# A change to a kernel

A Trainium2 kernel in raw Bass. Each change is traced through the code before it is run; then its result is given, and at the end why.

## The inputs

From the reference program:

~~~python
D_MODEL = 1024
BATCH = 1
SEQ = 512
DEPTH = 1
SSM_HEADS = 16
SSM_HEAD_DIM = 64
SSM_WIDTH = SSM_HEADS * SSM_HEAD_DIM
SSM_GROUPS = 2
SSM_STATE = 128
CONV_WIDTH = 4
CHUNK = 128
CONV_DIM = SSM_WIDTH + 2 * SSM_GROUPS * SSM_STATE
ATT_HEADS = 16
ATT_HEAD_DIM = 64
ATT_WIDTH = ATT_HEADS * ATT_HEAD_DIM
Q_BLOCK = 128
MIX_WIDTH = SSM_WIDTH + ATT_WIDTH
D_FF = 4 * D_MODEL
SPLITS = [SSM_WIDTH,
          SSM_WIDTH + CONV_DIM,
          SSM_WIDTH + CONV_DIM + SSM_HEADS,
          SSM_WIDTH + CONV_DIM + SSM_HEADS + ATT_WIDTH,
          SSM_WIDTH + CONV_DIM + SSM_HEADS + 2 * ATT_WIDTH,
          SSM_WIDTH + CONV_DIM + SSM_HEADS + 3 * ATT_WIDTH]
IN_COLS = SPLITS[-1] + ATT_HEADS
DEEPNORM_ALPHA = (2.0 * DEPTH) ** 0.25
DEEPNORM_BETA = (8.0 * DEPTH) ** -0.25
LN_EPS = 1e-5
RMS_EPS = 1e-5
HEAD_DIM = 64
N_Q_HEADS = 8
N_KV_HEADS = 2
Q_REP = N_Q_HEADS // N_KV_HEADS
ATTN_WIDTH = N_Q_HEADS * HEAD_DIM
KV_WIDTH = N_KV_HEADS * HEAD_DIM
WINDOW = 128
def setup_inputs(seed=0):
    out = dict(first_inputs(seed))
    for name, value in second_inputs(seed + 1).items():
        if name != "x":
            out[name + "_2"] = value
    return out
def setup_inputs(seed=0):
    import zlib
    import numpy as np
    out = dict(_drawn_inputs(seed))
    spreads = {}
    factors = {'conv_b': 6.241,
     'ln1_b': 2.981,
     'ln2_b': 3.117,
     'b_in_2': 3.012,
     'sinks_2': 50.595,
     'ln_v_g_2': 5.92,
     'ln_v_b_2': 25.869,
     'b_spatial_2': 4.199,
     'b_router_2': 3.664,
     'b_gate_2': 8.0,
     'b_up_2': 8.0,
     'b_down_2': 6.376,
     'ln2_b_2': 2.851,
     'b_out_2': 2.905}
    for name, (base, spread) in spreads.items():
        noise = np.random.default_rng([zlib.crc32(name.encode()), seed]).standard_normal(out[name].shape)
        drawn = base * np.exp(spread * noise) if base else spread * noise
        out[name] = __import__('jax').numpy.asarray(drawn.astype(out[name].dtype))
    for name, factor in factors.items():
        out[name] = (out[name] * factor).astype(out[name].dtype)
    return out
~~~

## The kernel

This version passes the check below. Parts that the changes do not touch are left out, as marked.

~~~python
from contextlib import ExitStack
import concourse.bass as bass
from concourse import mybir
F32 = mybir.dt.float32
BF16 = mybir.dt.bfloat16
I32 = mybir.dt.int32
U32 = mybir.dt.uint32
ALU = mybir.AluOpType
ACT = mybir.ActivationFunctionType
AX_X = mybir.AxisListType.X
P = 128
D = 1024
S = 512
T = S // P
KB = D // P
HALF = 512
SSM_HEADS = 16
HEAD = 64
# ... lines 19 to 26 left out
C_Z, C_XBC, C_DT, C_Q, C_F = 0, 1024, 2560, 2576, 5648
ALPHA = 2.0 ** 0.25
EPS = 1e-5
NEG = -1e30
EXPERTS = 32
TOP_K = 4
CAP = 128
MAX_SLOTS = S * TOP_K // CAP + EXPERTS - 1
LIST = MAX_SLOTS + 1
SLOT = 4096
# ... lines 37 to 39 left out
def rows_of(w, r0, nb, c0, nc_):
    return w[r0:r0 + nb * P, c0:c0 + nc_].rearrange("(k p) n -> p k n", p=P)
def plan_weights(A):
    w_ada, w_in, w_out = A["w_ada"][0], A["w_in"][0], A["w_out"][0]
    plan = []
    for q in range(4):
        plan.append((("ada1", q), 2048, [(0, 2 * 2048, rows_of(w_ada, 2 * q * P, 2, 0, 2048))]))
    cols = [("xbc", 0), ("xbc", 1), ("xbc", 2), ("z", 0), ("z", 1)]
    gates = 0
    for kind, n in cols:
        c0 = (C_XBC if kind == "xbc" else C_Z) + HALF * n
        plan.append(((kind, n), HALF, [(0, KB * HALF, rows_of(w_in, 0, KB, c0, HALF))]))
        for _ in range(2 if gates < KB else 0):
            plan.append((("ada2", gates), 4096, [(0, 4096, rows_of(w_ada, gates * P, 1, 2048, 4096))]))
            gates += 1
    for j in range(ATT_HEADS // 2):
        plan.append((("qkv", j), P, [(m * KB * P, KB * P, rows_of(w_in, 0, KB, C_Q + m * D + j * P, P))
                                     for m in range(3)]))
    for q in range(4):
        plan.append((("out", q), D, [(0, SLOT, rows_of(w_out, q * HALF, 4, 0, D))]))
    for g, kind in ((0, 0), (1, 0), (0, 1), (2, 0), (1, 1), (3, 0), (2, 1), (3, 1)):
        for h in range(2 if kind == 0 else 0):
            plan.append((("up", g, h), HALF, [(0, SLOT, rows_of(A["w_ff_in"][0], 0, KB, g * D + h * HALF, HALF))]))
        for h in range(2 if kind == 1 else 0):
            plan.append((("down", g, h), D, [(0, SLOT, rows_of(A["w_ff_out"][0], g * D + h * HALF, 4, 0, D))]))
# ... lines 65 to 72 stand in the diff
class Weights:
    def __init__(self, nc, ctx, A):
        self.plan = plan_weights(A)
        self.index = {c[0]: n for n, c in enumerate(self.plan)}
        self.ring = ctx.enter_context(nc.sbuf_tensor("weight_ring", [P, RING * SLOT], F32))
        self.landed = [ctx.enter_context(nc.semaphore(f"weights_landed{i}")) for i in range(RING)]
        self.used = ctx.enter_context(nc.semaphore("weights_used"))
        self.value, count = [], [0] * RING
        for n, (_, _, parts) in enumerate(self.plan):
            count[n % RING] += 16 * len(parts)
            self.value.append(count[n % RING])
        self.final = count
    def view(self, key):
        n = self.index[key]
        row = self.plan[n][1]
        size = sum(x[1] for x in self.plan[n][2])
        at = (n % RING) * SLOT
        return self.ring[:, at:at + size].rearrange("p (k n) -> p k n", n=row)
    def wait(self, pe, key):
        n = self.index[key]
        pe.wait_ge(self.landed[n % RING], self.value[n])
    def load(self, sp, keys):
        for key in keys:
            n = self.index[key]
            if n >= RING:
                sp.wait_ge(self.used, n - RING + 1)
            at = (n % RING) * SLOT
            for off, size, src in self.plan[n][2]:
                dst = self.ring[:, at + off:at + off + size].rearrange("p (k n) -> p k n", n=src.shape[-1])
                sp.dma_start(dst, src).then_inc(self.landed[n % RING], 16)
    def upto(self, sp, stop):
        keys = [c[0] for c in self.plan[self.sent:stop]]
# ... lines 105 to 107 left out
def chain(eng, sem):
    count = [0]
    def step(ins):
        count[0] += 1
        ins.then_inc(sem, 1)
        eng.wait_ge(sem, count[0])
    return step
def bc_mid(ap, n):
    return ap.unsqueeze(1).to_broadcast([ap.shape[0], n, ap.shape[-1]])
def bc_last(ap, n):
    return ap.unsqueeze(2).to_broadcast([ap.shape[0], ap.shape[-1], n])
# ... lines 119 to 121 left out
def stage_prepare(nc, A, G):
    with ExitStack() as ctx:
        def sb(name, shape, dt=F32):
            return ctx.enter_context(nc.sbuf_tensor(name, shape, dt))
        sem = G.sem
# ... lines 127 to 136 left out
        ps = G.ps
# ... lines 138 to 143 left out
        def _(pool):
            nc.gpsimd.memset(G.ident[:], 0.0).then_inc(consts, 1)
            nc.gpsimd.memset(G.tri[:], 1.0).then_inc(consts, 1)
# ... lines 147 to 157 left out
            keep(G.ident, ALU.not_equal, 0, -1, 1, 1.0).then_inc(ident_ok, 1)
            keep(G.ident_bf, ALU.not_equal, 0, -1, 1, 1.0).then_inc(ident_ok, 1)
            keep(G.tri, ALU.is_ge, 0, 1, -1, 0.0).then_inc(ident_ok, 1)
# ... lines 161 to 164 left out
            keep(halves, ALU.is_ge, 0, 1, -HEAD, 0.0).then_inc(consts, 1)
            pool.wait_ge(consts, 10)
            keep(halves, ALU.is_ge, HEAD - 1, -1, HEAD, 0.0).then_inc(ident_ok, 1)
        @block.scalar
        def _(act):
# ... lines 170 to 190 left out
            act.dma_start(G.w_dtf[:, :, 0:16], rows_of(wi, 0, KB, C_DT, 16)).then_inc(G.dtf_in, 16)
            act.dma_start(G.w_dtf[:, :, 16:32], rows_of(wi, 0, KB, C_F, 16)).then_inc(G.dtf_in, 16)
            for n, name in enumerate(("dt_bias", "f_bias", "a_log")):
                act.dma_start(G.head_rows[:, 16 * n:16 * n + 16],
                              A[name][0:1, :].to_broadcast([P, 16])).then_inc(G.dtf_in, 16)
# ... lines 196 to 203 left out
        def _(pe):
            pe.wait_ge(params_in, 16 * 11)
            pe.wait_ge(ident_ok, 8)
            nc.tensor.transpose(ps[:, 0, 0:R_ALL], prow[:], G.ident[0:R_ALL, 0:R_ALL]).then_inc(pcol_t, 1)
# ... lines 208 to 254 left out
def stage_streams(nc, A, G):
    with ExitStack() as ctx:
        def sb(name, shape, dt=F32):
            return ctx.enter_context(nc.sbuf_tensor(name, shape, dt))
        sem = G.sem
        ps = G.ps
# ... lines 261 to 279 left out
        diff_ok, rows_ok, g_rows, g_all, gcols, gstep = (sem(x) for x in (
# ... lines 281 to 292 left out
        def _(pool):
# ... lines 294 to 297 left out
            for m, c0 in ((0, 2 * D), (1, 5 * D)):
                pool.dma_start(bg[:, m, :], A["b_ada"][0:1, c0:c0 + D].to_broadcast([P, D])).then_inc(G.gate_bias_in, 16)
# ... lines 300 to 337 left out
        def _(pe):
# ... lines 339 to 344 left out
            def gate_chunk(k):
                G.W.wait(pe, ("ada2", k))
                w = G.W.view(("ada2", k))
                for b in range(2):
                    for j in range(4):
                        c0 = b * 2048 + j * HALF
# ... lines 351 to 366 left out
            for c, key in enumerate([("xbc", 0), ("xbc", 1), ("xbc", 2), ("z", 0), ("z", 1)]):
                G.W.wait(pe, key)
# ... lines 369 to 392 left out
        def _(dve):
# ... lines 394 to 413 left out
            nc.vector.tensor_tensor(G.av[:], v[:], bc_mid(mul[:], T), ALU.mult).then_inc(av_ok, 1)
            def sums():
# ... lines 416 to 420 left out
                nc.vector.tensor_tensor(G.decays[:, 64:128], G.decays[:, 0:64], G.acs[:], ALU.subtract).then_inc(diff_ok, 1)
# ... lines 422 to 440 left out
            for i in range(4):
                at = slice(4 * i, 4 * i + 4)
                nc.vector.scalar_tensor_tensor(out=G.mod2[:, at], in0=ps[:, 4 + i, 128 + 4 * i:132 + 4 * i],
                                               scalar=float(i // 2), in1=G.pcol[:, R_SH2 + 4 * i:R_SH2 + 4 * i + 4],
                                               op0=ALU.add, op1=ALU.add).then_inc(gstep, 1)
def stage_mixer(nc, A, G):
# ... lines 447 to 450 left out
    with ExitStack() as ctx:
        def sb(name, shape, dt=F32):
            return ctx.enter_context(nc.sbuf_tensor(name, shape, dt))
        sem = G.sem
        ps = G.ps
# ... lines 456 to 479 left out
        def _(sp):
            sp.wait_ge(G.sums_out, 32)
            for j in range(PAIRS):
# ... lines 483 to 486 left out
                sp.dma_start(acsb[:], G.sums_dram[8 * g:8 * g + 8, c * P:(c + 1) * P].unsqueeze(0)
                             .to_broadcast([P, 8, P])).then_inc(acs_in, 16)
                if j:
                    sp.wait_ge(q["logits_read"], UNITS * j)
                sp.dma_start(nb[:], G.sums_dram[16 + 2 * j:18 + 2 * j, :].unsqueeze(0)
                             .to_broadcast([P, 2, S])).then_inc(nb_in, 16)
# ... lines 493 to 514 left out
        def _(act):
# ... lines 516 to 546 left out
            def values_read(jj):
                act.wait_ge(q["pv_done"], jj + 1)
                nc.scalar.copy(G.mixT[:, 8 + jj, :], ps[:, B_PV, :]).then_inc(q["pv_read"], 1)
# ... lines 550 to 575 left out
        def _(pe):
# ... lines 577 to 611 left out
            def turn(U):
# ... lines 613 to 616 left out
                if U % UNITS == 1 and jj:
                    pe.wait_ge(q["pv_read"], jj)
# ... lines 619 to 621 left out
            def values(jj):
                pe.wait_ge(q["pt_copied"], UNITS * (jj + 1))
                if jj >= 1:
                    pe.wait_ge(q["pv_read"], jj)
# ... lines 626 to 698 left out
        def _(dve):
# ... lines 700 to 714 left out
            def inverse(U):
                dve.wait_ge(q["exp_done"], U + 1)
                n = ((U % UNITS) // 2 + 1) * P
                nc.vector.reciprocal(st[:, 2, U % 4:U % 4 + 1], st[:, 1, U % 4:U % 4 + 1]).then_inc(q["rinv_ready"], 1)
# ... lines 719 to 731 left out
            def ssm_in(n):
# ... lines 733 to 738 left out
                nc.vector.tensor_tensor(xc[:], ps[:, B_X, :].rearrange("p (h w) -> p h w", w=HEAD),
                                        bc_last(G.dt[:, c, 8 * g:8 * g + 8], HEAD), ALU.mult).then_inc(q["xc_ready"], 1)
                dve.wait_ge(acs_in, 16 * (n + 1))
                nc.vector.tensor_tensor(dm[:], acsb[:], bc_last(G.acs[:, heads], P),
                                        ALU.subtract).then_inc(q["dm_sub"], 1)
# ... lines 744 to 799 left out
class Norm:
    def __init__(self, nc, ctx, G, name, gain, shift):
        def sem(x):
            return G.sem(f"{name}_{x}")
        self.nc, self.G, self.gain, self.shift = nc, G, gain, shift
        self.u_ok, self.var_ok, self.root_ok = sem("u_ok"), sem("var_ok"), sem("root_ok")
        self.normed, self.step, self.gain_in = sem("normed"), sem("step"), sem("gain_in")
# ... lines 807 to 810 left out
        self.chain = None
    def load(self, eng):
        eng.dma_start(self.gb[:, 0, :], self.gain.to_broadcast([P, D])).then_inc(self.gain_in, 16)
        eng.dma_start(self.gb[:, 1, :], self.shift.to_broadcast([P, D])).then_inc(self.gain_in, 16)
    def moments(self, dve, t):
# ... lines 816 to 822 left out
        nc.vector.tensor_scalar(self.mv[:, t, 2:3], self.mv[:, t, 1:2], EPS, None, ALU.add).then_inc(self.var_ok, 1)
    def root(self, act, t):
        act.wait_ge(self.var_ok, t + 1)
        self.nc.scalar.activation(self.mv[:, t, 2:3], self.mv[:, t, 2:3], ACT.Sqrt).then_inc(self.root_ok, 1)
# ... lines 827 to 840 left out
def stage_out(nc, A, G):
    with ExitStack() as ctx:
        def sb(name, shape, dt=F32):
            return ctx.enter_context(nc.sbuf_tensor(name, shape, dt))
        sem = G.sem
        ps = G.ps
# ... lines 847 to 866 left out
        def _(act):
            for b in range(MB):
                if b >= 2:
                    act.wait_ge(ss_done, b - 1)
                nc.scalar.activation(sq[:, b % 2, :], G.mixT[:, b, :], ACT.Square).then_inc(sq_ok, 1)
            for m in range(2):
                act.wait_ge(ss_read, m + 1)
                nc.scalar.activation(rr[:, m, :], rr[:, m, :], ACT.Sqrt).then_inc(rt_ok, 1)
# ... lines 875 to 908 left out
        def _(dve):
            for m in range(2):
                dve.wait_ge(ss_done, KB * (m + 1))
                nc.vector.tensor_scalar(rr[:, m, :], ps[:, 6 + m, :], 1.0 / D, EPS, ALU.mult, ALU.add).then_inc(ss_read, 1)
            for m in range(2):
                dve.wait_ge(rt_ok, m + 1)
                nc.vector.reciprocal(rr[:, m, :], rr[:, m, :]).then_inc(r_ok, 1)
# ... lines 916 to 935 left out
def stage_ffn(nc, A, G):
    with ExitStack() as ctx:
        def sb(name, shape, dt=F32):
            return ctx.enter_context(nc.sbuf_tensor(name, shape, dt))
        sem = G.sem
        ps = G.ps
# ... lines 942 to 951 left out
        def _(sp):
            ln.load(sp)
            G.W.upto(sp, G.W.index[("q2",)] + RING)
            sp.wait_ge(G.y_zeroed, 16 * (MAX_SLOTS - EXPERTS))
# ... lines 956 to 1048 left out
def stage_second(nc, A, G):
    NB = 2 * T
    with ExitStack() as ctx:
        def sb(name, shape, dt=F32):
            return ctx.enter_context(nc.sbuf_tensor(name, shape, dt))
        sem = G.sem
        ps = G.ps
# ... lines 1056 to 1058 left out
        u = sb("u2", [P, T, HALF])
        g = sb("g2", [P, T, HALF])
        gx = sb("g2_sq", [P, T, HALF])
# ... lines 1062 to 1066 left out
        wsp = sb("w_spatial", [P, 8, P])
        wspT = sb("w_spatial_T", [P, 8, P])
        bsp_rows = sb("b_spatial_rows", [8, P])
        bsp = sb("b_spatial_cols", [P, 8])
        tb = sb("token_bias", [P, 1152])
        lnr = sb("gate_norm_rows", [P, 2, HALF])
        gs = sb("gate_stats", [P, 4, 32])
        b_out = sb("b_out_row", [P, D])
        names = ("params fm_done q_ok k_ok v_ok tm_done tm_read gelu_ok lg_done max_ok neg_ok exp_ok esink_ok sum_ok rinv_ok "
                 "p_ok pt_done pt_read pv_done pv_read wt_done wt_ok gstep gsq_ok groot_ok gn_mid gn_mid2 gn_ok sg_done sg_ok "
                 "sgT_done sgT_ok y_done y_read turned h_ok sm_step out_b").split()
        q = {x: sem("s2_" + x) for x in names}
        ln = Norm(nc, ctx, G, "ln1b", A["ln1_g_2"][0:1, :], A["ln1_b_2"][0:1, :])
        block = ctx.enter_context(nc.Block())
        @block.sync
        def _(sp):
            w = [(sinks[:], A["sinks_2"][0:1, :].to_broadcast([P, Q_HEADS])),
                 (tb[:], A["b_in_2"][0:1, 640:1792].to_broadcast([P, 1152])),
                 (wsp[:], A["w_spatial_2"][0].rearrange("g t s -> t g s")),
                 (bsp_rows[:], A["b_spatial_2"][0]),
                 (lnr[:, 0, :], A["ln_v_g_2"][0:1, :].to_broadcast([P, HALF])),
                 (lnr[:, 1, :], A["ln_v_b_2"][0:1, :].to_broadcast([P, HALF])),
                 (b_out[:], A["b_out_2"][0:1, :].to_broadcast([P, D]))]
            for dst, src in w:
# ... lines 1091 to 1096 stand in the diff
        @block.gpsimd
        def _(pool):
            pool.wait_ge(q["params"], 16 * 7)
            for n in range(NB):
                blk = n // 2
                lo = 0 if blk else P
# ... lines 1103 to 1119 stand in the diff
                act.wait_ge(q["neg_ok"], n + 1)
                if n:
                    act.wait_ge(q["pt_done"], n)
                for h in range(4):
                    x = nc.scalar.activation(pr[:, h, lo:], ps[:, 2 + h // 2, (h % 2) * 256 + lo:(h % 2) * 256 + 256],
# ... lines 1125 to 1139 stand in the diff
            for t in range(T):
                ln.root(act, t)
            for k in range(0, KB, 2):
                act.wait_ge(q["turned"], KB)
                nc.scalar.copy(G.hT[:, k, :], ps[:, k, :]).then_inc(q["h_ok"], 1)
        @block.tensor
        def _(pe):
            G.W.wait(pe, ("q2",))
            w = G.W.view(("q2",))
            for j in range(4):
                for k in range(KB):
                    for a in range(2):
                        m = nc.tensor.matmul(ps[HEAD * a:HEAD * a + HEAD, j, :], w[:, k, 256 * a + HEAD * j:256 * a + HEAD * (j + 1)],
# ... lines 1153 to 1162 left out
                for k in range(KB):
                    m = nc.tensor.matmul(ps[:, 5, t * P:(t + 1) * P], G.hT[:, k, t * P:(t + 1) * P], w[:, k, P:2 * P],
                                         start=(k == 0), stop=(k == KB - 1))
            m.then_inc(q["fm_done"], 1)
# ... lines 1167 to 1173 stand in the diff
                if n >= 2:
                    pe.wait_ge(q["tm_read"], n - 1)
                for k in range(KB):
                    m = nc.tensor.matmul(ps[:, n % 2, :], G.hT[:, k, t * P:(t + 1) * P], w[:, k, :],
# ... lines 1178 to 1182 left out
            def logits(n):
                blk, kv = n // 2, n % 2
                if n:
                    pe.wait_ge(q["exp_ok"], n)
                r = slice(HEAD * kv, HEAD * kv + HEAD)
# ... lines 1188 to 1194 left out
                        nc.tensor.matmul(out[:, P:], query, kT[r, 0:P], start=True, stop=False)
                    m = nc.tensor.matmul(out[:, P:], G.ident_bf[:], G.causal_bf[:], start=False, stop=True)
                m.then_inc(q["lg_done"], 1)
            def turn(n):
# ... lines 1199 to 1204 stand in the diff
                                                pr[:, h, b * P:(b + 1) * P], G.ident[:])
                m.then_inc(q["pt_done"], 1)
            def values(n):
                blk, kv = n // 2, n % 2
                pe.wait_ge(q["pt_read"], n + 1)
                if n:
                    pe.wait_ge(q["pv_read"], n)
                for h in range(4):
                    out = ps[HEAD * (h % 2):HEAD * (h % 2) + HEAD, 6, (h // 2) * P:(h // 2 + 1) * P]
                    first = 0 if blk else 1
                    for b in range(first, 2):
# ... lines 1216 to 1221 stand in the diff
            for n in range(NB):
                logits(n)
# ... lines 1224 to 1235 stand in the diff
                m.then_inc(q["sg_done"], 1)
            pe.wait_ge(q["sg_ok"], 8)
            for b in range(4):
                for t in range(T):
                    m = nc.tensor.transpose(ps[:, 4 + b, t * P:(t + 1) * P], u[:, t, b * P:(b + 1) * P], G.ident[:])
                m.then_inc(q["sgT_done"], 1)
            pe.wait_ge(q["sgT_ok"], 4)
            for h in range(2):
                G.W.wait(pe, ("out2", h))
            for t in range(T):
                for h in range(2):
                    for k in range(KB):
                        w = G.W.view(("out2", k // 4))
                        m = nc.tensor.matmul(ps[:, 2 * t + h, :], mixT[:, k, t * P:(t + 1) * P],
                                             w[:, k % 4, h * HALF:(h + 1) * HALF], start=(k == 0), stop=(k == KB - 1))
                m.then_inc(q["y_done"], 1)
            pe.wait_ge(q["y_read"], T)
            for t in range(T):
                pe.wait_ge(ln.ready, t + 1)
                for k in range(KB):
                    m = nc.tensor.transpose(ps[:, k, t * P:(t + 1) * P], G.X[:, t, k * P:(k + 1) * P], G.ident[:])
# ... lines 1257 to 1259 left out
        def _(dve):
            for j in range(4):
                dve.wait_ge(q["fm_done"], j + 1)
                nc.vector.tensor_scalar(qT[:, j, :], ps[:, j, :], G.pcol[:, R_B2 + j:R_B2 + j + 1], HEAD ** -0.5,
# ... lines 1264 to 1267 left out
            dve.wait_ge(q["params"], 16 * 7)
            nc.vector.tensor_tensor(vt[:], ps[:, 5, :].rearrange("p (t n) -> p t n", n=P), bc_mid(tb[:, 0:P], T),
                                    ALU.add).then_inc(q["v_ok"], 1)
            def softmax(n):
# ... lines 1272 to 1275 left out
                dve.wait_ge(q["lg_done"], n + 1)
                for h in range(2):
                    x = nc.vector.tensor_reduce(st[:, 0, 2 * h:2 * h + 2],
                                                ps[:, 2 + h, :].rearrange("p (h n) -> p h n", n=256)[:, :, lo:],
                                                AX_X, ALU.max)
                step(x)
                step(nc.vector.tensor_tensor(st[:, 0, :], st[:, 0, :], sink, ALU.max))
                step(nc.vector.tensor_tensor(st[:, 3, :], sink, st[:, 0, :], ALU.subtract))
                nc.vector.tensor_scalar(st[:, 1, :], st[:, 0, :], -1.0, None, ALU.mult).then_inc(q["neg_ok"], 1)
            def inverse(n):
                dve.wait_ge(q["esink_ok"], n + 1)
# ... lines 1287 to 1299 stand in the diff
                if n:
                    dve.wait_ge(q["pv_done"], n)
                for h in range(2):
# ... lines 1303 to 1327 stand in the diff
                nc.vector.scalar_tensor_tensor(out=uu, in0=ps[:, h // 2, (h % 2) * 256:(h % 2) * 256 + 256]
                                               .rearrange("p (c n) -> p c n", n=HEAD), scalar=bsp[:, h:h + 1], in1=uu,
                                               op0=ALU.add, op1=ALU.mult).then_inc(q["sg_ok"], 1)
# ... lines 1331 to 1346 left out
def stage_route(nc, A, G):
    TK = T * TOP_K
    E = EXPERTS
    with ExitStack() as ctx:
        def sb(name, shape, dt=F32):
# ... lines 1352 to 1359 stand in the diff
        idxf = sb("choice_expert", [P, T, TOP_K])
        neg = sb("neg_top", [P, T])
        ex = sb("gate_exp", [P, T, TOP_K])
# ... lines 1363 to 1367 left out
        oh = sb("choice_onehot", [P, TK, E])
        pick = sb("picked", [P, TK, E])
        mem = sb("members", [P, T, E])
        pos = sb("position", [P, T, E])
        tmp = sb("route_tmp", [P, T, E])
        cnt = sb("counts", [P, E])
        nb = sb("slots_of", [P, 2, E])
        base = sb("slot_base", [P, E])
        over = sb("over", [P, T, E])
        sl = sb("choice_slot", [P, TK])
        col = sb("choice_col", [P, TK])
        rowf = sb("choice_rowf", [P, TK])
        colhot = sb("col_onehot", [P, 2, P])
# ... lines 1381 to 1393 stand in the diff
            nc.gpsimd.iota(iota_i[:], pattern=[[1, P]], base=0, channel_multiplier=0).then_inc(q["iota_ok"], 1)
            nc.gpsimd.iota(tok_i[:], pattern=[[P, T]], base=0, channel_multiplier=1).then_inc(q["iota_ok"], 1)
        @block.scalar
        def _(act):
            for t in range(T):
                act.wait_ge(q["neg_ok"], t + 1)
                nc.scalar.activation(ex[:, t, :], top[:, t, 0:TOP_K], ACT.Exp, bias=neg[:, t:t + 1],
# ... lines 1401 to 1407 stand in the diff
                                         start=(k == 0), stop=(k == KB - 1))
            m.then_inc(q["lg_done"], 1)
            pe.wait_ge(q["mem_ok"], 1)
            for t in range(T):
                for b in range(t):
                    nc.tensor.matmul(ps[:, 1, t * E:(t + 1) * E], G.ones[:], mem[:, b, :], start=(b == 0), stop=False)
                nc.tensor.matmul(ps[:, 1, t * E:(t + 1) * E], G.strict[:], mem[:, t, :], start=(t == 0), stop=True)
            for t in range(T):
                m = nc.tensor.matmul(ps[:, 2, 0:E], G.ones[:], mem[:, t, :], start=(t == 0), stop=(t == T - 1))
            m.then_inc(q["cnt_done"], 1)
            for c in range(TK):
                pe.wait_ge(q["hot_ok"], c + 1)
                nc.tensor.matmul(ps[:, 3, 0:LIST], colhot[:, c % 2, :], slothot[:, c % 2, :], start=(c == 0),
                                 stop=(c == TK - 1)).then_inc(q["hot_used"], 1)
        @block.vector
        def _(dve):
            step = chain(dve, q["step"])
            dve.wait_ge(q["iota_ok"], 2)
# ... lines 1426 to 1432 stand in the diff
                step(nc.vector.max(top[:, t, :], lg[:, t, :]))
                nc.vector.max_index(idx[:, t, :], top[:, t, :], lg[:, t, :])
                nc.vector.tensor_scalar(neg[:, t:t + 1], top[:, t, 0:1], -1.0, None, ALU.mult).then_inc(q["neg_ok"], 1)
            dve.wait_ge(q["neg_ok"], T)
            step(nc.vector.tensor_copy(idxf[:], idx[:, :, 0:TOP_K]))
            step(nc.vector.tensor_tensor(oh[:], bc_mid(iota[:, 0:E], TK), bc_last(idxf[:].rearrange("p t k -> p (t k)"), E),
                                         ALU.is_equal))
            nc.vector.tensor_reduce(mem[:], oh[:].rearrange("p (t k) e -> p t e k", k=TOP_K), AX_X, ALU.add)\
                .then_inc(q["mem_ok"], 1)
            dve.wait_ge(q["exp_ok"], T)
            step(nc.vector.reciprocal(gsum[:, 1, :], gsum[:, 0, :]))
            nc.vector.tensor_tensor(G.gates[:], ex[:], bc_last(gsum[:, 1, :], TOP_K), ALU.mult)
            dve.wait_ge(q["cnt_done"], 1)
            step(nc.vector.tensor_copy(cnt[:], ps[:, 2, 0:E]))
            nc.vector.tensor_copy(pos[:], ps[:, 1, 0:T * E].rearrange("p (t e) -> p t e", e=E))
# ... lines 1448 to 1453 left out
            while s < E:
                nc.vector.tensor_copy(nb[:, 1 - a, 0:s], nb[:, a, 0:s])
                step(nc.vector.tensor_tensor(nb[:, 1 - a, s:], nb[:, a, s:], nb[:, a, 0:E - s], ALU.add))
                a, s = 1 - a, 2 * s
            upto = nb[:, a, :]
            step(nc.vector.tensor_tensor(base[:], upto, base[:], ALU.subtract))
            nc.vector.tensor_scalar(G.last_slot[:], upto[:, E - 1:E], -1.0, None, ALU.add)
            step(nc.vector.tensor_tensor(cmp_[:], bc_mid(upto, LIST), bc_last(iota[:, 0:LIST], E), ALU.is_le))
            step(nc.vector.tensor_reduce(sef[:], cmp_[:], AX_X, ALU.add))
            nc.vector.tensor_scalar(G.slot_expert[:], sef[:], float(E - 1), None, ALU.min)
# ... lines 1464 to 1477 left out
            for c in range(TK):
                if c >= 2:
                    dve.wait_ge(q["hot_used"], c - 1)
                nc.vector.tensor_scalar(colhot[:, c % 2, :], iota[:], col[:, c:c + 1], None, ALU.is_equal)
                nc.vector.tensor_scalar(slothot[:, c % 2, :], iota[:, 0:LIST], sl[:, c:c + 1],
                                        tok[:, c // TOP_K:c // TOP_K + 1], ALU.is_equal, ALU.mult).then_inc(q["hot_ok"], 1)
# ... lines 1484 to 1486 left out
            dve.wait_ge(q["hot_used"], TK)
            step(nc.vector.tensor_copy(G.slot_tokens[:], ps[:, 3, 0:LIST]))
class Experts:
    PLACES = 6
    def __init__(self, nc, ctx, A):
        self.A = A
        self.ring = ctx.enter_context(nc.sbuf_tensor("expert_ring", [P, self.PLACES, 4, D], F32))
        self.rows = ctx.enter_context(nc.sbuf_tensor("bias_rows", [1, 3, D], F32))
        self.landed = [ctx.enter_context(nc.semaphore(f"expert_landed{i}")) for i in range(self.PLACES)]
        self.gu_rows_in = ctx.enter_context(nc.semaphore("gate_up_bias_in"))
        self.d_row_in = ctx.enter_context(nc.semaphore("down_bias_in"))
# ... lines 1498 to 1514 left out
def stage_experts(nc, A, G):
    X = G.experts
    with ExitStack() as ctx:
        def sb(name, shape, dt=F32):
            return ctx.enter_context(nc.sbuf_tensor(name, shape, dt))
        sem = G.sem
        ps = G.ps
# ... lines 1522 to 1710 left out
                nc.vector.tensor_tensor(gt[:], gt[:], sg[:], ALU.mult).then_inc(q["step"], 1)
# ... lines 1712 to 1727 left out
def stage_final(nc, A, G):
    TK = T * TOP_K
    with ExitStack() as ctx:
        def sb(name, shape, dt=F32):
            return ctx.enter_context(nc.sbuf_tensor(name, shape, dt))
        sem = G.sem
# ... lines 1734 to 1777 left out
def make_shared(nc, ctx, A):
    def sb(name, shape, dt=F32):
        return ctx.enter_context(nc.sbuf_tensor(name, shape, dt))
    def sem(name):
        return ctx.enter_context(nc.semaphore(name))
    G = Shared()
    G.ps = ctx.enter_context(nc.psum_tensor("banks", [P, 8, HALF], F32))
    G.ident, G.tri, G.strict, G.ones, G.late = (sb(x, [P, P]) for x in ("ident", "tri", "strict", "ones", "late"))
    G.ident_bf, G.causal_bf, G.before_bf = (sb(x, [P, P], BF16) for x in ("ident_bf", "causal_bf", "before_bf"))
    G.pcol = sb("param_cols", [P, P])
    G.mod2 = sb("mod2_cols", [P, 2 * KB])
    G.c_act = sb("c_act", [P, KB])
    G.hT = sb("hT", [P, KB, S])
    G.sums_dram = nc.dram_tensor("running_sums", [32, S], F32)
    G.h_dram = nc.dram_tensor("h_rows", [S, D], F32)
    G.y_dram = nc.dram_tensor("expert_rows", [MAX_SLOTS * CAP, D], F32)
    G.h_out, G.y_out, G.y_zeroed = sem("h_out"), sem("y_out"), sem("y_zeroed")
# ... lines 1795 to 1800 stand in the diff
        made = []
        def sem(name):
            made.append(ctx.enter_context(nc.semaphore(name)))
            return made[-1]
        G.sem = sem
# ... lines 1806 to 1812 left out
def build(nc, A):
    with ExitStack() as ctx:
        G = make_shared(nc, ctx, A)
        def sbc(c, name, shape, dt=F32):
            return c.enter_context(nc.sbuf_tensor(name, shape, dt))
        with ExitStack() as first:
            G.W = Weights(nc, first, A)
            with ExitStack() as gates:
# ... lines 1821 to 1835 left out
                G.X = ctx.enter_context(nc.sbuf_tensor("X", [P, T, D], F32, side="right"))
                with ExitStack() as y:
                    G.Y = sbc(y, "Y1", [P, 2, D])
# ... lines 1839 to 1844 stand in the diff
        G.gates = sbc(ctx, "choice_gates", [P, T, TOP_K])
        G.choice_row = sbc(ctx, "choice_row", [P, T * TOP_K], I32)
        G.slot_tokens = sbc(ctx, "slot_tokens", [P, LIST], I32)
        G.slot_expert = sbc(ctx, "slot_expert", [P, LIST], I32)
        G.last_slot = sbc(ctx, "last_slot", [P, 1], I32)
# ... lines 1850 to 1853 left out
        run_stage(nc, A, G, stage_final, last=True)
_INS = ['x', 'c', 'w_ada', 'b_ada', 'w_in', 'conv_w', 'conv_b', 'dt_bias', 'a_log', 'd_skip',
        'ssm_norm_w', 'f_bias', 'attn_norm_w', 'w_out', 'ln1_g', 'ln1_b', 'w_ff_in', 'w_ff_out',
        'ln2_g', 'ln2_b', 'w_in_2', 'b_in_2', 'sinks_2', 'ln_v_g_2', 'ln_v_b_2', 'w_spatial_2',
        'b_spatial_2', 'w_out_2', 'b_out_2', 'ln1_g_2', 'ln1_b_2', 'w_router_2', 'b_router_2',
# ... lines 1859 to 1878 left out
~~~

## The check

Each version is built for the chip and then run in the instruction-level simulator with its race detector on. The run must end, and the outputs must be finite and agree with the reference within bounds. A version can fail by a data race, a semaphore race, a deadlock, NaN or inf, wrong values, a read of memory that it has not written, or a refusal by the build. The simulator fills memory that was never written with NaN and refuses most reads of bytes that still belong to an earlier tile.

## Change 1, to the kernel above

~~~diff
--- before.py
+++ after.py
@@ -65,8 +65,8 @@
     w2 = A["w_in_2"][0]
     plan.append((("q2",), HALF, [(0, SLOT, rows_of(w2, 0, KB, 0, HALF))]))
     plan.append((("kv2",), 2 * P, [(0, KB * 2 * P, rows_of(w2, 0, KB, HALF, 2 * P))]))
+    plan.append((("g2",), HALF, [(0, SLOT, rows_of(w2, 0, KB, 1280, HALF))]))
     plan.append((("u2",), HALF, [(0, SLOT, rows_of(w2, 0, KB, 768, HALF))]))
-    plan.append((("g2",), HALF, [(0, SLOT, rows_of(w2, 0, KB, 1280, HALF))]))
     for q in range(2):
         plan.append((("out2", q), D, [(0, SLOT, rows_of(A["w_out_2"][0], q * HALF, 4, 0, D))]))
     return plan
@@ -1091,6 +1091,8 @@
                 sp.dma_start(dst, src).then_inc(q["params"], 16)
             ln.load(sp)
             G.W.upto(sp, len(G.W.plan))
+            sp.dma_start(G.w_router[:], A["w_router_2"][0].rearrange("(k p) n -> p k n", p=P)).then_inc(G.router_in, 16)
+            sp.dma_start(G.b_router[:], A["b_router_2"][0:1, :].to_broadcast([P, EXPERTS])).then_inc(G.router_in, 16)
             for t in range(T):
                 sp.wait_ge(ln.ready, t + 1)
                 sp.dma_start(G.h_dram[t * P:(t + 1) * P, :], G.X[:, t, :]).then_inc(G.h_out, 16)
@@ -1103,17 +1105,18 @@
                 pool.wait_ge(q["rinv_ok"], n + 1)
                 nc.gpsimd.tensor_tensor(pr[:, :, lo:], pr[:, :, lo:], bc_last(st[:, 5, :], 2 * P - lo), ALU.mult)\
                     .then_inc(q["p_ok"], 1)
-            pool.wait_ge(q["gn_mid"], 1)
-            for i, op in ((0, ALU.mult), (1, ALU.add)):
-                nc.gpsimd.tensor_tensor(g[:], g[:], bc_mid(lnr[:, i, :], T), op).then_inc(q["gn_ok"], 1)
-                pool.wait_ge(q["gn_ok"], i + 1)
+                if n == NB - 2:
+                    pool.wait_ge(q["gn_mid"], 1)
+                    for i, op in ((0, ALU.mult), (1, ALU.add)):
+                        nc.gpsimd.tensor_tensor(g[:], g[:], bc_mid(lnr[:, i, :], T), op).then_inc(q["gn_ok"], 1)
+                        pool.wait_ge(q["gn_ok"], i + 1)
             for t in range(T):
                 ln.gain_shift(pool, t)
         @block.scalar
         def _(act):
             def gelu(n):
                 act.wait_ge(q["tm_read"], n + 1)
-                x = (u if n < T else g)[:, n % T, :]
+                x = (g if n < T else u)[:, n % T, :]
                 nc.scalar.activation(x, x, ACT.Gelu_apprx_tanh).then_inc(q["gelu_ok"], 1)
             for n in range(NB):
                 lo = 0 if n // 2 else P
@@ -1125,15 +1128,21 @@
                                              ACT.Exp, bias=st[:, 1, h:h + 1], accum_out=st[:, 2, h:h + 1])
                 x.then_inc(q["exp_ok"], 1)
                 nc.scalar.activation(st[:, 3, :], st[:, 3, :], ACT.Exp).then_inc(q["esink_ok"], 1)
+                if n == T:
+                    for i in range(T):
+                        gelu(i)
+                if n == T + 1:
+                    act.wait_ge(q["gstep"], 2)
+                    nc.scalar.activation(gx[:], g[:], ACT.Square).then_inc(q["gsq_ok"], 1)
+                if n == NB - 1:
+                    for i in range(T, 2 * T):
+                        gelu(i)
                 act.wait_ge(q["pv_done"], n + 1)
                 nc.scalar.copy(mixT[:, 2 * (n % 2):2 * (n % 2) + 2, (n // 2) * P:(n // 2 + 1) * P],
                                ps[:, 6, 0:2 * P].rearrange("p (b n) -> p b n", n=P)).then_inc(q["pv_read"], 1)
-            for n in range(2 * T):
-                gelu(n)
-            act.wait_ge(q["gstep"], 2)
-            nc.scalar.activation(gx[:], g[:], ACT.Square).then_inc(q["gsq_ok"], 1)
-            act.wait_ge(q["gstep"], 4)
-            nc.scalar.activation(gs[:, 2, :], gs[:, 2, :], ACT.Sqrt).then_inc(q["groot_ok"], 1)
+                if n == T + 1:
+                    act.wait_ge(q["gstep"], 4)
+                    nc.scalar.activation(gs[:, 2, :], gs[:, 2, :], ACT.Sqrt).then_inc(q["groot_ok"], 1)
             for b in range(2):
                 act.wait_ge(q["sgT_done"], 2 * b + 2)
                 nc.scalar.copy(mixT[:, 4 + 2 * b + 1, :], ps[:, 4 + 2 * b + 1, :]).then_inc(q["sgT_ok"], 1)
@@ -1167,7 +1176,7 @@
             pe.wait_ge(q["fm_done"], 6)
             nc.tensor.nop().then_inc(G.W.used, 1)
             def token_major(n):
-                key = ("u2",) if n < T else ("g2",)
+                key = ("g2",) if n < T else ("u2",)
                 G.W.wait(pe, key)
                 w = G.W.view(key)
                 t = n % T
@@ -1199,6 +1208,8 @@
                 pe.wait_ge(q["p_ok"], n + 1)
                 if n:
                     pe.wait_ge(q["pt_read"], n)
+                if n == 2:
+                    pe.wait_ge(q["wt_ok"], 2)
                 for h in range(4):
                     for b in range(0 if n // 2 else 1, 2):
                         m = nc.tensor.transpose(ps[:, 4 + h // 2, ((h % 2) * 2 + b) * P:((h % 2) * 2 + b + 1) * P],
@@ -1216,6 +1227,11 @@
                         m = nc.tensor.matmul(out, vt[:, blk - 1 + b, HEAD * kv:HEAD * kv + HEAD], pT[:, h, b, :],
                                              start=(b == first), stop=(b == 1))
                 m.then_inc(q["pv_done"], 1)
+            def spatial_turned():
+                pe.wait_ge(q["params"], 16 * 7)
+                for h in range(8):
+                    nc.tensor.transpose(ps[:, 4 + h // 4, (h % 4) * P:(h % 4 + 1) * P], wsp[:, h, :], G.ident[:])
+                nc.tensor.transpose(ps[:, 7, 0:8], bsp_rows[:], G.ident[0:8, 0:8]).then_inc(q["wt_done"], 1)
             pe.wait_ge(q["q_ok"], 4)
             pe.wait_ge(q["k_ok"], 1)
             pe.wait_ge(q["v_ok"], 1)
@@ -1224,12 +1240,12 @@
                 token_major(n)
                 turn(n)
                 values(n)
-            pe.wait_ge(q["params"], 16 * 7)
-            for h in range(8):
-                nc.tensor.transpose(ps[:, 4 + h // 4, (h % 4) * P:(h % 4 + 1) * P], wsp[:, h, :], G.ident[:])
-            nc.tensor.transpose(ps[:, 7, 0:8], bsp_rows[:], G.ident[0:8, 0:8]).then_inc(q["wt_done"], 1)
+                if n == 1:
+                    spatial_turned()
             pe.wait_ge(q["gn_ok"], 2)
             pe.wait_ge(q["wt_ok"], 3)
+            pe.wait_ge(q["tm_read"], NB)
+            pe.wait_ge(q["exp_ok"], NB)
             for h in range(8):
                 m = nc.tensor.matmul(ps[:, h // 2, (h % 2) * 256:(h % 2) * 256 + 256].rearrange("p (c n) -> p c n", n=HEAD),
                                      wspT[:, h, :], g[:, :, h * HEAD:(h + 1) * HEAD], start=True, stop=True)
@@ -1287,13 +1303,41 @@
                 dve.wait_ge(q["exp_ok"], n + 1)
                 sm(nc.vector.tensor_tensor(st[:, 4, :], st[:, 2, :], st[:, 3, :], ALU.add))
                 nc.vector.reciprocal(st[:, 5, :], st[:, 4, :]).then_inc(q["rinv_ok"], 1)
+            g3 = g[:].rearrange("p t (a n) -> p (t a) n", n=HEAD)
+            gx3 = gx[:].rearrange("p t (a n) -> p (t a) n", n=HEAD)
+            step = chain(dve, q["gstep"])
+            def spatial_weights():
+                dve.wait_ge(q["wt_done"], 1)
+                for h in range(2):
+                    nc.vector.tensor_tensor(wspT[:, 4 * h:4 * h + 4, :], ps[:, 4 + h, :].rearrange("p (g n) -> p g n", n=P),
+                                            bc_mid(G.tri[:], 4), ALU.mult).then_inc(q["wt_ok"], 1)
+                nc.vector.tensor_copy(bsp[:], ps[:, 7, 0:8]).then_inc(q["wt_ok"], 1)
+            def gate_mean():
+                dve.wait_ge(q["gelu_ok"], T)
+                nc.vector.tensor_reduce(gs[:, 0, :], g3, AX_X, ALU.add).then_inc(q["gn_mid2"], 1)
+                dve.wait_ge(q["gn_mid2"], 1)
+                step(nc.vector.tensor_scalar(gs[:, 1, :], gs[:, 0, :], 1.0 / HEAD, None, ALU.mult))
+            def gate_centred():
+                step(nc.vector.tensor_tensor(g3, g3, bc_last(gs[:, 1, :], HEAD), ALU.subtract))
+            def gate_variance():
+                dve.wait_ge(q["gsq_ok"], 1)
+                step(nc.vector.tensor_reduce(gs[:, 0, :], gx3, AX_X, ALU.add))
+                step(nc.vector.tensor_scalar(gs[:, 2, :], gs[:, 0, :], 1.0 / HEAD, EPS, ALU.mult, ALU.add))
+            def gate_scaled():
+                dve.wait_ge(q["groot_ok"], 1)
+                step(nc.vector.reciprocal(gs[:, 3, :], gs[:, 2, :]))
+                nc.vector.tensor_tensor(g3, g3, bc_last(gs[:, 3, :], HEAD), ALU.mult).then_inc(q["gn_mid"], 1)
             sm = chain(dve, q["sm_step"])
             for n in range(NB):
                 softmax(n)
                 inverse(n)
+                if n == T + 1:
+                    gate_centred()
+                if n == T + 2:
+                    gate_scaled()
                 dve.wait_ge(q["tm_done"], n + 1)
-                x = (u if n < T else g)[:, n % T, :]
-                c0 = P if n < T else P + HALF
+                x = (g if n < T else u)[:, n % T, :]
+                c0 = P + HALF if n < T else P
                 nc.vector.tensor_tensor(x, ps[:, n % 2, :], tb[:, c0:c0 + HALF], ALU.add).then_inc(q["tm_read"], 1)
                 dve.wait_ge(q["pt_done"], n + 1)
                 first = 0 if n // 2 else 1
@@ -1303,25 +1347,13 @@
                     x = nc.vector.tensor_copy(pT[:, 2 * h:2 * h + 2, first:, :],
                                               ps[:, 4 + h, :].rearrange("p (h b n) -> p h b n", b=2, n=P)[:, :, first:, :])
                 x.then_inc(q["pt_read"], 1)
-            dve.wait_ge(q["wt_done"], 1)
-            for h in range(2):
-                nc.vector.tensor_tensor(wspT[:, 4 * h:4 * h + 4, :], ps[:, 4 + h, :].rearrange("p (g n) -> p g n", n=P),
-                                        bc_mid(G.tri[:], 4), ALU.mult).then_inc(q["wt_ok"], 1)
-            nc.vector.tensor_copy(bsp[:], ps[:, 7, 0:8]).then_inc(q["wt_ok"], 1)
-            g3 = g[:].rearrange("p t (a n) -> p (t a) n", n=HEAD)
-            gx3 = gx[:].rearrange("p t (a n) -> p (t a) n", n=HEAD)
-            dve.wait_ge(q["gelu_ok"], 2 * T)
-            step = chain(dve, q["gstep"])
-            nc.vector.tensor_reduce(gs[:, 0, :], g3, AX_X, ALU.add).then_inc(q["gn_mid2"], 1)
-            dve.wait_ge(q["gn_mid2"], 1)
-            step(nc.vector.tensor_scalar(gs[:, 1, :], gs[:, 0, :], 1.0 / HEAD, None, ALU.mult))
-            step(nc.vector.tensor_tensor(g3, g3, bc_last(gs[:, 1, :], HEAD), ALU.subtract))
-            dve.wait_ge(q["gsq_ok"], 1)
-            step(nc.vector.tensor_reduce(gs[:, 0, :], gx3, AX_X, ALU.add))
-            step(nc.vector.tensor_scalar(gs[:, 2, :], gs[:, 0, :], 1.0 / HEAD, EPS, ALU.mult, ALU.add))
-            dve.wait_ge(q["groot_ok"], 1)
-            step(nc.vector.reciprocal(gs[:, 3, :], gs[:, 2, :]))
-            nc.vector.tensor_tensor(g3, g3, bc_last(gs[:, 3, :], HEAD), ALU.mult).then_inc(q["gn_mid"], 1)
+                if n == 1:
+                    spatial_weights()
+                if n == T:
+                    gate_mean()
+                if n == T + 1:
+                    gate_variance()
+            dve.wait_ge(q["gelu_ok"], NB)
             for h in range(8):
                 dve.wait_ge(q["sg_done"], 2 * (h // 2) + 2)
                 uu = u[:, :, h * HEAD:(h + 1) * HEAD]
@@ -1352,8 +1384,7 @@
             return ctx.enter_context(nc.sbuf_tensor(name, shape, dt))
         sem = G.sem
         ps = G.ps
-        w_r = sb("w_router", [P, KB, E])
-        b_r = sb("b_router", [P, E])
+        w_r, b_r = G.w_router, G.b_router
         lg = sb("router_logits", [P, T, E])
         top = sb("top8", [P, T, 8])
         idx = sb("top8_index", [P, T, 8], U32)
@@ -1381,13 +1412,11 @@
         slothot = sb("slot_token", [P, 2, LIST])
         cmp_ = sb("slot_compare", [P, LIST, E])
         sef = sb("slot_expertf", [P, LIST])
-        names = "in lg_done iota_ok step exp_ok mem_ok cnt_done hot_ok hot_used list_done neg_ok".split()
+        names = "lg_done iota_ok step exp_ok mem_ok cnt_done hot_ok hot_used list_done neg_ok".split()
         q = {x: sem("rt_" + x) for x in names}
         block = ctx.enter_context(nc.Block())
         @block.sync
         def _(sp):
-            sp.dma_start(w_r[:], A["w_router_2"][0].rearrange("(k p) n -> p k n", p=P)).then_inc(q["in"], 16)
-            sp.dma_start(b_r[:], A["b_router_2"][0:1, :].to_broadcast([P, E])).then_inc(q["in"], 16)
             G.experts.prefetch(sp)
         @block.gpsimd
         def _(pool):
@@ -1401,7 +1430,7 @@
                                      accum_out=gsum[:, 0, t:t + 1]).then_inc(q["exp_ok"], 1)
         @block.tensor
         def _(pe):
-            pe.wait_ge(q["in"], 32)
+            pe.wait_ge(G.router_in, 32)
             for t in range(T):
                 for k in range(KB):
                     m = nc.tensor.matmul(ps[:, 0, t * E:(t + 1) * E], G.hT[:, k, t * P:(t + 1) * P], w_r[:, k, :],
@@ -1426,7 +1455,7 @@
             nc.vector.tensor_copy(iota[:], iota_i[:])
             nc.vector.tensor_copy(tok[:], tok_i[:])
             dve.wait_ge(q["lg_done"], 1)
-            dve.wait_ge(q["in"], 32)
+            dve.wait_ge(G.router_in, 32)
             step(nc.vector.tensor_tensor(lg[:], ps[:, 0, 0:T * E].rearrange("p (t e) -> p t e", e=E),
                                          bc_mid(b_r[:], T), ALU.add))
             for t in range(T):
@@ -1795,6 +1824,7 @@
     G.sums_out, G.decays_ok, G.dtf_in = sem("sums_out"), sem("decays_ok"), sem("dtf_in")
     G.gate_bias_in, G.xg_in = sem("gate_bias_in"), sem("xg_in")
     G.choice_in = [sem(f"choice_in{i}") for i in range(8)]
+    G.router_in = sem("router_in")
     return G
 def run_stage(nc, A, G, stage, last=False):
     with ExitStack() as ctx:
@@ -1839,6 +1869,8 @@
                     run_stage(nc, A, G, stage_out)
                 mixed.close()
                 run_stage(nc, A, G, stage_ffn)
+            G.w_router = ctx.enter_context(nc.sbuf_tensor("w_router", [P, KB, EXPERTS], F32, side="right"))
+            G.b_router = ctx.enter_context(nc.sbuf_tensor("b_router", [P, EXPERTS], F32, side="right"))
             with ExitStack() as y:
                 G.Y = sbc(y, "Y2", [P, 2, D])
                 run_stage(nc, A, G, stage_second)
~~~

### Trace

1. Hunks in order.
 - Plan: ("g2",) moves ahead of ("u2",) in the weight ring.
 - SP: router weight and bias DMAs move into stage_second, onto `G.router_in`.
 - Pool: the gain/shift passes over `g` move to n == NB-2 = 6.
 - ACT: `gelu` covers g first and then u, at n=4 and n=7; Square and Sqrt go at n=5.
 - PE `token_major`: key swapped. PE `turn`: a `wt_ok` wait at n=2. PE `spatial_turned` (banks 4, 5, 7) runs at n=1. Before the spatial matmuls (banks 0-3), waits on `tm_read` and `exp_ok` are added.
 - DVE: spatial weights at n=1, gate norm spread over n=4, 5, 6.
 - stage_route takes `G.w_router`, `G.b_router`, `G.router_in`; build and make_shared create them.

2. Does the weight order match its use? `token_major` takes `("g2",) if n < T else ("u2",)`, and the plan lists g2 first. `wait` and `view` index by key. The `used` increments inside token_major are left out; consumption order equals plan order, so the in-order count keeps its meaning.

3. Are the router tensors written before their read? SP issues both loads into `G.w_router[:]` and `G.b_router[:]`, 16 each, on `G.router_in`. PE and DVE in stage_route wait for 32, the total of both DMAs, so both have landed. The tensors are allocated in build before `run_stage(nc, A, G, stage_second)`, in `ctx`, so they outlive both stages. Shapes [128,8,32] and [128,32] match their sources. Growth while stage_second is live is 1024+128 = 1152 bytes per partition; the total cannot be formed because RING and other allocations are left out.

4. Banks 4, 5 and 7 for `spatial_turned` at n=1. `values(1)` has waited `pt_read` ≥ 2, so DVE has copied turn(1) out of banks 4 and 5. The transposes then write 4, 5 and 7. turn(2) waits `wt_ok` ≥ 2, the two DVE reads of 4 and 5. Bank 7 is read by the third increment, and its next writer comes after `wt_ok` ≥ 3. `wsp` and `bsp_rows` are covered by `params` ≥ 112. This closes.

5. Could the n=4..6 schedule lock?
 - n=4: ACT finishes the Exps and `esink_ok` 5, then gelu(0..3) needs `tm_read` up to 4, given by DVE at n=3. DVE ends n=4 with `gelu_ok` ≥ 4, mean, gstep=1.
 - n=5: ACT gives `exp_ok` 6, then waits gstep 2. DVE passes inverse(5), centres, gstep=2. ACT squares, then waits `pv_done` 6. DVE passes `tm_done` 6 and `pt_done` 6, copies pT, waits `gsq_ok`, and reaches gstep 4. PE values(5) needs `pt_read` 6 and `pv_read` 5, both supplied earlier. ACT then does Sqrt.
 - n=6: DVE inverse(6) gives `rinv_ok` 7, gate_scaled takes `groot_ok` 1 and gives `gn_mid`. Pool multiplies p first, then takes `gn_mid`.
 - n=7: ACT gives exp_ok 8 and esink_ok 8 before gelu(4..7), whose last wait is `tm_read` 8. DVE reaches it after inverse(7) and token_major(7), which needs only `tm_read` 6. No cycle.

6. Gate arithmetic. `gs[:,1]` is read after gstep 1; `gs[:,2]` is written at gstep 4, rooted by ACT, and read after `groot_ok`; `gs[:,3]` follows gstep 5. Pool passes over g are separated by `gn_ok`. Bias columns follow the swap: g uses P+HALF, u uses P. softmax calls `step` before the gate chain's old definition, so its own binding must sit in left-out lines of the passing code; the later name does not alter that.

7. Spatial matmuls write banks 0-3. Readers of 0 and 1 are the DVE adds, closed by `tm_read` ≥ 8. The last readers of 2 and 3 are the DVE maxima, which precede `neg_ok`, and the ACT Exps, closed by `exp_ok` ≥ 8. `g` is covered by `gn_ok` ≥ 2, `wspT` and `bsp` by `wt_ok` ≥ 3. DVE's use of `u` is covered by `gelu_ok` ≥ 8.

8. The removed block carried other orderings, since ACT used to run all gelus after its last `pv_read` copy. Bank 6 is read by ACT: `nc.scalar.copy(mixT[...], ps[:, 6, 0:2 * P]...).then_inc(q["pv_read"], 1)`. The next writer of bank 6 is PE: `nc.tensor.transpose(ps[:, 4 + b, t * P:(t + 1) * P], u[...]...)` with b = 2, covering all 512 columns, 0-255 among them. What orders the copy of n=7 before it?
 - PE waits on `pv_read` are `pe.wait_ge(q["pv_read"], n)` in values; at n=7 that is 7, the copy of n=6. No printed wait asks for 8.
 - After values(7), PE waits `gn_ok` 2 (from the n=6 work), `wt_ok` 3, `tm_read` 8, `exp_ok` 8, then `sg_ok` 8. `exp_ok` 8 comes before the copy on ACT.
 - `sg_ok` is DVE's. DVE waits `gelu_ok` 8 and `sg_done`. In the new ACT order gelu(7) stands under `if n == NB - 1`, ahead of `act.wait_ge(q["pv_done"], n + 1)` and the copy. So `gelu_ok` 8 says nothing about the copy.
 - `sgT_ok` 4 does follow the copy on ACT, but PE waits for it only after the transposes.

9. Was it ordered before? Formerly gelu(0..7) and Sqrt followed the last copy, `gelu_ok` 2T fed the gate norm, `gn_ok` followed, and PE's wait on `gn_ok` implied the copy. That chain is gone. Now the read of bank 6 by ACT and the write by PE are unordered. The PSUM page of the Trainium skill states that two different engines touching the same bank and quadrant at once is an error that hardware does not arbitrate, so order must come from a semaphore. The eight DVE products in between make an overlap in time unlikely, but they do not establish an order.

10. Remaining places. Banks 4 and 5 before the same transposes are closed by `pt_read` 8 in values(7), and bank 7 by `wt_ok` 3. The mixT slice of the last copy is read by PE after `sgT_ok` 4, which includes the later ACT increments.

11. Weighing: no cycle, unwritten read or value fault follows from the printed lines. The unordered pair on bank 6 exists in the dependency graph on every schedule, and a race detector should report it. Forecast: a data race between ACT's n=7 copy from bank 6 and PE's b=2 transposes.

Verdict before the run: it fails with a data race (chance of passing: 8 in 100).

### Result

The version failed with a data race.

~~~text
PsumBankConflict: PSUM bank conflict (core 0): PE WRITE(banks) and the earlier Activation READ(banks) both use PSUM bank 6, partitions 0-31, and nothing orders them: the earlier instruction is Activation instruction #319 and engine PE is only synchronized with Activation instructions through #318.
Prior Instruction I-5326 : ACT TensorCopy wait:S[s2_pv_done]>=8 out=[dt.float32@mix2T_set+1408:[[4096, 128], [512, 2], [1, 128]]] in=[dt.float32@banks_set+3072:[[4096, 128], [1, 256]]]  update:S[s2_pv_read]++1
Current Instruction I-5813 :  PE Matmult out=[dt.float32@banks_set+3072:[[4096, 128], [1, 128]]] in=[dt.float32@ident_set:[[128, 128], [1, 128]], dt.float32@u2_set+256:[[2048, 128], [1, 128]]] start_tensor_calc=True stop_tensor_calc=True is_transpose=True tile_size=(128, 128) tile_position=(0, 0) 
~~~

## Trying a fix

Steps 8 and 9 found this fault. I-5326 is ACT's copy for n=7, which waits `s2_pv_done` >= 8 and reads bank 6; I-5813 is PE's b=2, t=0 transpose of `u`. ACT #318 is likely gelu(7), #319 the copy. PE needs a wait for `pv_read` 8.

~~~diff
--- before.py
+++ after.py
@@ -1247,4 +1247,5 @@
             pe.wait_ge(q["tm_read"], NB)
             pe.wait_ge(q["exp_ok"], NB)
+            pe.wait_ge(q["pv_read"], NB)
             for h in range(8):
                 m = nc.tensor.matmul(ps[:, h // 2, (h % 2) * 256:(h % 2) * 256 + 256].rearrange("p (c n) -> p c n", n=HEAD),
~~~

`pv_read` rises once per n, so NB = 8 counts the last copy, and PE now holds it before any later write of bank 6. ACT's copy needs only gelu(7) and `pv_done` 8, both supplied before this wait, so no cycle forms. The wait also covers the slices of `mixT` that ACT's `pv_read` copies write, but not those behind `sgT_ok`. The remaining risk is a fault that the first one hid: stage_route's changed timing in left-out lines. Chance of passing: 85 in 100.

The patched version passed the check.

The run confirms that `pe.wait_ge(q["pv_read"], NB)` orders the n=7 copy before the transposes, and that the feared risk, stage_route, does not fail the check; the patched version was not run on a chip. It cures the fault but adds more order than needed: the spatial matmuls, which write banks 0-3, now wait too and cannot overlap that copy. The same line after `pe.wait_ge(q["sg_ok"], 8)` would leave them free and still stand before the transposes.

## Why change 1 failed

The rule that decides the case comes from the message and from the PSUM page of the Trainium skill: two engines that use one bank and quadrant need an order between them. On a chip an overlap would be a collision error; the DVE products in between make it unlikely. In the kernel before, no `pv_read` wait guarded the last copy: it was protected only because every gelu, the Square and the Sqrt came after it on ACT, and `gn_ok` after them.

The trace in hindsight. The forecast of the trace was right. Step 8 decided it: no printed wait asks for `pv_read` 8, and gelu(7) stands before the copy on ACT. Step 9 names the lost chain correctly. Recounted, the 1152 bytes and the `pv_read` values hold. Step 6 leans on left-out lines for softmax's `step`, and its words "the later name does not alter that" do not follow: the change binds the gate chain's `step` before the loop that calls softmax, so softmax is unaffected only if its binding is local to it, which the earlier kernel's running does not show. Step 2 leans on the left-out `used` increments. The patched version passes with only the one added wait, which settles the doubts of steps 2 to 7 for the simulator.

To carry over. When work on an engine is moved ahead of that engine's last access to a PSUM bank or another buffer, check whether a semaphore raised by that work was what told a later user on another engine that the access was done.
